# A change to a kernel

A Trainium2 kernel in Tile. Each change is traced through the code before it is run; then its result is given, and at the end why.

## The inputs

From the reference program:

~~~python
D_MODEL = 2048
BATCH = 1
SEQ = 256
DEPTH = 2
N_A_LAYERS = DEPTH // 2
N_B_LAYERS = DEPTH - N_A_LAYERS
MEM_LEN = 256
MEM_HEADS = 4
MEM_HEAD_DIM = 128
MEM_WIDTH = MEM_HEADS * MEM_HEAD_DIM
MIX_WIDTH = D_MODEL
POOL_WIDTH = MIX_WIDTH - MEM_WIDTH
POOL_WINDOWS = (2, 4, 8, 16)
N_POOL_GROUPS = len(POOL_WINDOWS)
POOL_GROUP = POOL_WIDTH // N_POOL_GROUPS
DIFF_HEAD_DIM = 64
DIFF_V_DIM = 2 * DIFF_HEAD_DIM
DIFF_HEADS = POOL_WIDTH // DIFF_V_DIM
DIFF_QK_WIDTH = DIFF_HEADS * DIFF_HEAD_DIM
DIFF_V_WIDTH = DIFF_HEADS * DIFF_V_DIM
KV_WIDTH = 2 * DIFF_QK_WIDTH + DIFF_V_WIDTH
ROPE_THETA = 500000.0
ROPE_DIM = DIFF_HEAD_DIM // 4
D_FF = 4 * D_MODEL
Q_BLOCK = 128
EPS = 1e-6
NEG_INF = -1e30
kernel_name = 'yoco_pool_diffattn_memory_hybrid'
_drawn_inputs = setup_inputs
def setup_inputs(seed: int = 0) -> dict:
    key = jax.random.key(seed)
    ks = jax.random.split(key, 20)
    f32 = jnp.float32
    def nrm(k, shape, scale):
        return jax.random.normal(k, shape, f32) * scale
    def gain(k, shape, noise=0.02):
        return 1.0 + noise * jax.random.normal(k, shape, f32)
    return {
        'x': nrm(ks[0], (BATCH, SEQ, D_MODEL), 1.0),
        'mem': nrm(ks[1], (BATCH, MEM_LEN, D_MODEL), 1.0),
        'mix_norm': gain(ks[2], (DEPTH, D_MODEL)),
        'w_in': nrm(ks[3], (DEPTH, D_MODEL, MIX_WIDTH), D_MODEL ** -0.5),
        'w_out': nrm(ks[4], (DEPTH, MIX_WIDTH, D_MODEL), 0.5 * MIX_WIDTH ** -0.5),
        'mem_norm': gain(ks[5], (DEPTH, D_MODEL)),
        'w_mem_kv': nrm(ks[6], (DEPTH, D_MODEL, 2 * MEM_WIDTH), D_MODEL ** -0.5),
        'mem_q_norm': gain(ks[7], (DEPTH, MEM_HEAD_DIM)),
        'mem_k_norm': gain(ks[8], (DEPTH, MEM_HEAD_DIM)),
        'ffn_norm': gain(ks[9], (DEPTH, D_MODEL)),
        'w_ff1': nrm(ks[10], (DEPTH, D_MODEL, D_FF), D_MODEL ** -0.5),
        'w_ff2': nrm(ks[11], (DEPTH, D_FF, D_MODEL), 0.5 * D_FF ** -0.5),
        'pool_w': nrm(ks[12], (N_A_LAYERS, N_POOL_GROUPS, POOL_GROUP, POOL_GROUP), POOL_GROUP ** -0.5),
        'pool_scale': gain(ks[13], (N_A_LAYERS, POOL_WIDTH), 0.1),
        'kv_norm': gain(ks[14], (D_MODEL,)),
        'w_kv': nrm(ks[15], (D_MODEL, KV_WIDTH), D_MODEL ** -0.5),
        'k_norm': gain(ks[16], (DIFF_HEAD_DIM,)),
        'q_norm': gain(ks[17], (N_B_LAYERS, DIFF_HEAD_DIM)),
        'diff_lambda': nrm(ks[18], (N_B_LAYERS, 4, DIFF_HEAD_DIM), 0.1),
        'subln_norm': gain(ks[19], (N_B_LAYERS, DIFF_V_DIM)),
    }
def setup_inputs(seed=0):
    import zlib
    import numpy as np
    out = dict(_drawn_inputs(seed))
    spreads = {}
    factors = {'mix_norm': 6.318,
     'mem_norm': 8.0,
     'mem_q_norm': 8.0,
     'mem_k_norm': 8.0,
     'ffn_norm': 3.539,
     'kv_norm': 8.0,
     'k_norm': 8.0,
     'q_norm': 8.0,
     'subln_norm': 8.0}
    for name, (base, spread) in spreads.items():
        noise = np.random.default_rng([zlib.crc32(name.encode()), seed]).standard_normal(out[name].shape)
        drawn = base * np.exp(spread * noise) if base else spread * noise
        out[name] = __import__('jax').numpy.asarray(drawn.astype(out[name].dtype))
    for name, factor in factors.items():
        out[name] = (out[name] * factor).astype(out[name].dtype)
    return out
~~~

## The kernel

This version passes the check below. Parts that the changes do not touch are left out, as marked.

~~~python
import math
from contextlib import ExitStack
import numpy as np
import concourse.bass as bass
import concourse.tile as tile
from concourse import mybir
from concourse._compat import with_exitstack
F32 = mybir.dt.float32
F32R = mybir.dt.float32r
BF16 = mybir.dt.bfloat16
AF = mybir.ActivationFunctionType
ALU = mybir.AluOpType
AX = mybir.AxisListType
PSUM = bass.MemoryType.PSUM
P = 128
T = 256
NK = 16
HEADS = 12
EPS = 1e-6
LAM_INIT = 0.8 - 0.6 * math.exp(-0.3)
NH = 725
NBLK = 5800
SLOTS, AHEAD, LOADS, KOFF, RAWS = 6, 3, 3, 2, 4
LAG = 4
DOWN = 36
CN = 0.5 ** (1.0 / 3.0)
LNC = math.log(CN)
G_MIX, G_MEM, G_FFN, G_KV = 0, 32, 64, 96
G_PS, G_MQ, G_MK, G_QN, G_KN, G_SUB = 112, 124, 126, 128, 129, 130
G_QR, G_KR = 131, 163
NPAR = 195
C_ID, C_MASK, C_COS, C_SIN, C_INV = 0, 128, 256, 288, 320
NCST = 336
NLAM = 256
# ... lines 35 to 42 left out
class Plan:
    def __init__(self):
        self.entries = []
        self.npos = 0
        self.jobs = []
        self.slabs = []
        self.whole = set()
    def close(self):
        prep = []
        for job in self.jobs:
            if job[0] == "N" and job[1] // 2 in self.whole:
                if job[1] % 2:
                    continue
# ... lines 56 to 58 left out
            prep.append(job)
        self.prep = prep
        self.where = {job: i for i, job in enumerate(prep)}
        self.loads = []
        self.need = {}
        for p in prep:
            if p[0] == "K":
                self.loads += [("S", p[1], 0), ("S", p[1], 1)]
            elif p[0] == "N" and p[1] % 2 == 0:
                self.loads.append(("N", p[1] // 2))
            elif p[0] == "R":
                self.loads.append(("N", p[1]))
            self.need[p] = len(self.loads) - 1
        rows = sorted(self.loads, key=lambda r: r[0] == "N" and 8 * r[1] + 8 > self.npos)
        self.row = {r: h for h, r in enumerate(rows)}
        of = {}
        pos = 0
        for what in self.entries:
            of.setdefault(pos // 8, []).append(what)
            pos += what[4]
        self.order = []
        for r in rows:
            self.order += of[r[1]] if r[0] == "N" else self.slabs[r[1]][r[2]]
class Feed:
    def __init__(self, tc, wst, wpool, rows, plan, dry):
        self.tc, self.nc, self.wst, self.wpool, self.rows = tc, tc.nc, wst, wpool, rows
        self.plan, self.dry = plan, dry
# ... lines 86 to 88 left out
        self.raw = {}
# ... lines 90 to 92 left out
        if not dry:
            self.hi = wpool.tile([P, SLOTS * 512], F32R, name="hi_ring")
            self.lo = wpool.tile([P, SLOTS * 512], F32R, name="lo_ring")
# ... lines 96 to 104 left out
                t = self.wpool.tile([P, 1024], F32, tag="raw", bufs=RAWS, name=f"raw{h}")
            else:
                t = self.rows.tile([P, 1024], F32, tag="rows", bufs=3, name=f"slab{h}")
# ... lines 108 to 129 left out
        self.at = a + n
        return a
    def _split(self, job, src, n):
# ... lines 133 to 135 left out
        if a < SLOTS:
            hi, lo = self.hi[:, a * 512 : (a + n) * 512], self.lo[:, a * 512 : (a + n) * 512]
        else:
            c = (a - SLOTS) * 512
            hi, lo = (self.extra[:, b + c : b + c + n * 512] for b in (0, 1024))
# ... lines 141 to 146 left out
    def _prepare(self, p):
        sub, add = self.nc.vector.tensor_sub, self.nc.vector.tensor_add
# ... lines 149 to 169 left out
        if p[2] == 0:
            sub(t, t, ra[:, 512:1024])
        if p[2] == 2:
            two = rb.rearrange("p (a c) -> p a c", a=2)
            add(two, t.unsqueeze(1).to_broadcast([P, 2, 512]), two)
# ... lines 175 to 177 left out
    def fill(self, job):
        i = self.plan.where[job]
        while self.pp < min(i + 1 + AHEAD, len(self.plan.prep)):
            if not self._prepare(self.plan.prep[self.pp]):
                assert self.pp > i
                break
            self.pp += 1
    def free(self, job):
        for i in self.split.pop(job)[2]:
            self.busy[i] = False
    def skip(self, what):
        if self.dry:
            self.plan.entries.append(what)
        self.pos += what[4]
    def quad(self, what):
        job = ("N", self.pos // 4)
        if self.dry:
            self.plan.entries.append(what)
            if self.pos % 4 == 0:
                self.plan.jobs.append(job)
                if self.rows_whole:
                    self.plan.whole.add(self.pos // 8)
            return Nothing(), Nothing()
        if self.pos // 8 in self.plan.whole:
# ... lines 202 to 209 left out
    def block(self, what):
        hi, lo = self.quad(what)
        s = slice(self.pos % 4 * P, self.pos % 4 * P + P)
        return hi[:, s], lo[:, s]
    def used(self, n=1):
        self.pos += n
        if self.dry:
            self.plan.npos = self.pos
        elif (self.pos - 1) // 8 in self.plan.whole:
            if self.pos % 8 == 0:
                self.free(("R", self.pos // 8 - 1))
        elif self.pos % 4 == 0:
            self.free(("N", self.pos // 4 - 1))
    def slab(self, rows):
        if self.dry:
            self.plan.slabs.append(rows)
        self.slab_no += 1
        return self.slab_no - 1
    def job(self, n, j):
        job = ("S", n, j)
        if self.dry:
            self.plan.jobs.append(job)
            return Nothing(), Nothing()
        self.fill(job)
        return self.split[job][:2]
# ... lines 235 to 259 stand in the diff
    def __getitem__(self, key):
        p, k, *rest = key
        n = NK // 2
        if isinstance(k, slice):
            h = k.start // n
            k = slice(k.start - n * h, k.stop - n * h)
        else:
            h, k = divmod(k, n)
        return self.parts[h][(p, k, *rest)]
@with_exitstack
def trunk(ctx: ExitStack, tc: tile.TileContext, *args):
# ... lines 271 to 274 left out
    program(ctx, tc, plan, False, *args)
    return plan.order
def program(ctx, tc, plan, dry, xT, memT, par, lam, cst, wst, yT):
    nc = tc.nc
    cp = ctx.enter_context(tc.tile_pool(name="cp", bufs=1))
    sp = ctx.enter_context(tc.tile_pool(name="sp", bufs=1))
    wp = ctx.enter_context(tc.tile_pool(name="wp", bufs=1))
# ... lines 282 to 287 stand in the diff
    pend = {}
    now = [0]
    def at(d, fn, rank=0):
        pend.setdefault(now[0] + d, []).append((rank, fn))
    def tick():
        now[0] += 1
        for _, fn in sorted(pend.pop(now[0], []), key=lambda r: r[0]):
            fn()
    def flush():
        while pend:
# ... lines 298 to 300 left out
    def bk(tag, name, shape=(P, 512)):
        return pp.tile(list(shape), F32, tag=tag, bufs=1, name=name)
    turnm = [0]
    def mmt(name):
        turnm[0] += 1
        return bk(f"m{(turnm[0] - 1) % 3}", name)
    def stt(out, a, s, b, op0, op1, **kw):
        nc.vector.scalar_tensor_tensor(out=out, in0=a, scalar=s, in1=b, op0=op0, op1=op1, **kw)
    param = cp.tile([P, NPAR], F32, name="param")
    const = cp.tile([P, NCST - P], F32, name="const")
    def in_halves(name):
        return Halves(
            [sp.tile([P, NK // 2, 512], F32R, tag=f"S2{i}", name=f"{name}{i}") for i in "ab"]
        )
    memraw = sp.tile([P, NK, T], F32, tag="S1", name="memraw")
    resid = sp.tile([P, NK, T], F32, name="resid")
    gmem = cp.tile([P, NK], F32, name="gmem")
    nc.scalar.dma_start(gmem, par[:, G_MEM : G_MEM + NK])
    def load_mem(k, n):
        nc.sync.dma_start(memraw[:, k : k + n, :], memT[:, k : k + n, :])
    def load_x(k, n):
        nc.sync.dma_start(resid[:, k : k + n, :], xT[:, k : k + n, :])
    load_mem(0, 1)
    if not dry:
        feed.load(1)
    load_mem(1, 1)
    if not dry:
        feed.load(2)
    load_mem(2, 2)
    if not dry:
# ... lines 331 to 333 left out
    if not dry:
        feed.load(4)
    load_mem(5, 2)
    ident = const[:, C_ID : C_ID + P]
# ... lines 338 to 348 left out
    for _ in range(9):
# ... lines 350 to 352 left out
    def rsqrt(out, mean):
# ... lines 354 to 356 left out
        nc.scalar.activation(h, l, AF.Exp, bias=lnc, scale=-0.5)
# ... lines 358 to 360 left out
        stt(t2, mean, EPS, t, ALU.add, ALU.mult)
        stt(out, t2, 3.0 * CN * CN, h, ALU.subtract, ALU.mult, reverse0=True)
    def rough(lns, n):
        w = [cp.tile([P, 16], F32, tag="w8", bufs=8, name="rc")[:, :n] for _ in range(2)]
        for c, v, kw in lns:
            nc.scalar.activation(w[0][:, c], v, AF.Ln, **kw)
        nc.scalar.activation(w[1], w[0], AF.Exp, bias=lnc, scale=-0.5)
        return w[1]
    def rsqrt_cols(out, v, h=None):
        n = v.shape[-1]
        if h is None:
            h = rough([(slice(0, n), v, {})], n)
        w = [cp.tile([P, 16], F32, tag="w8", bufs=8, name="rc")[:, :n] for _ in range(2)]
# ... lines 374 to 378 left out
    def split_gain(dst, src, g):
        nc.scalar.activation(dst[:, 0:T], src, AF.Copy, scale=g)
        stt(dst[:, T : 2 * T], src, g, dst[:, 0:T].bitcast(F32), ALU.mult, ALU.subtract)
    def split_plain(dst, src):
        nc.scalar.copy(dst[:, 0:T], src)
        nc.vector.tensor_sub(dst[:, T : 2 * T], src, dst[:, 0:T].bitcast(F32))
    def a_part(ps, w, l, n, ks, xs, first=True, last=True):
        ks = list(ks)
# ... lines 387 to 402 left out
    def c_tile(ps, w, l, n, ks, xs):
        for i, k in enumerate(ks):
            hi, lo = feed.block((w, l, k, n, 1))
# ... lines 406 to 411 left out
    def wide_step(ps, what, xs, k, i=None, w_first=False):
        i = k if i is None else i
        hi, lo = feed.quad(what)
# ... lines 415 to 425 left out
    def b_tile(ps, w, l, c, xs):
        for k in range(NK - 2):
            wide_step(ps, (w, l, k, c, 4), xs, k)
        last = range(NK - 2, NK)
# ... lines 430 to 442 left out
    def rstd_from(name):
        st = stat("st_" + name)
        parts = tp.tile([P, 2, T], F32R, tag="rowsq", bufs=1, name="parts")
# ... lines 446 to 460 left out
        col = cp.tile([P, 2], F32, tag="c_" + name, name="c_" + name)
# ... lines 462 to 465 left out
    def key_rows(ps, cols, d):
        n = 512 // d
        raw = tp.tile([P, 2, 512], F32, tag="rows", bufs=3, name="krow")
# ... lines 469 to 471 left out
            sq = tp.tile([P, 512], F32, tag="rowsq", bufs=1, name="ksq")
# ... lines 473 to 480 left out
        for t in range(2):
            rows = raw[:, t, :].rearrange("p (h d) -> p h d", d=d)
# ... lines 483 to 486 left out
        raw = tp.tile([P, 2, 512], F32, tag="rows", bufs=3, name="qrow")
# ... lines 488 to 491 left out
            sq = tp.tile([P, 512], F32, tag="rowsq", bufs=1, name="qsq")
# ... lines 493 to 511 left out
    def rope(raw, tabs):
        rows = raw.rearrange("p t (h d) -> p t h d", d=64)
# ... lines 514 to 535 left out
    def turned(raw, i, tag):
        t4 = bk(tag, "tr", (P, 2, T))
# ... lines 538 to 543 left out
    def turn_rows(raw, i, dst, g, tag=None):
        nc.scalar.activation(dst, turned(raw, i, tag or ("o" if i else "t")), AF.Copy, scale=g)
    def turn_split(raw, i, dst, g, tag=None):
        t4 = turned(raw, i, tag or ("o" if i else "t"))
# ... lines 548 to 551 left out
    held = {}
    def mem_query(src, gq, cols):
# ... lines 554 to 568 left out
        def root(st):
# ... lines 570 to 572 left out
            def scale():
                rsqrt_cols(y, v2)
                nc.vector.tensor_mul(y, y, cols[0])
# ... lines 576 to 579 left out
    def mem_head(q, y, k, v, e, pT, out, lag, tag, o_tag):
        def scores():
# ... lines 582 to 592 left out
            for t in range(2):
                nc.scalar.activation(
                    e[:, t, :], s[:, t, :], AF.Exp, bias=m[:, t : t + 1], scale=y[:, t : t + 1],
                    accum_out=z[:, t : t + 1],
                )
            def norm():
                zr = cp.tile([P, 2], F32, tag="m2", bufs=12, name="mm_rec")
                nc.vector.reciprocal(zr, z)
                for t in range(2):
                    if o_tag == "o":
                        nc.scalar.activation(
                            e[:, t, :], e[:, t, :], AF.Copy, scale=zr[:, t : t + 1]
# ... lines 605 to 607 left out
            at(2, norm)
        def turn():
            t4 = bk("t", "mt", (P, 2, T))
            for mb in range(2):
                for t in range(2):
                    nc.tensor.transpose(
                        t4[:, mb, t * P : t * P + P], e[:, t, mb * P : mb * P + P], ident
                    )
            nc.scalar.copy(pT[:, 0], t4)
            nc.vector.tensor_sub(pT[:, 1], t4, pT[:, 0].bitcast(F32))
        def pv():
# ... lines 619 to 625 left out
            nc.scalar.copy(out[:, 0:T], o)
            nc.vector.tensor_sub(out[:, T : 2 * T], o, out[:, 0:T].bitcast(F32))
        at(lag, scores, 3)
        at(lag + 4, turn, 2)
        at(lag + 8, pv, 1)
# ... lines 631 to 645 left out
    def later_square(n):
        if n == 0:
            acc["x"] = vp.tile([P, T], F32, tag="acc", bufs=1, name="acc")
            nc.scalar.activation(acc["x"], resid[:, 0, :], AF.Square)
            return
        sq = vt("later")
        nc.scalar.activation(sq, resid[:, n, :], AF.Square)
        nc.vector.tensor_add(acc["x"], acc["x"], sq)
    def resid_add(ps, n):
        nc.vector.tensor_add(resid[:, n, :], resid[:, n, :], ps[:, 0:T])
        nc.vector.tensor_add(resid[:, n, :], resid[:, n, :], ps[:, T : 2 * T])
    def resid_done(n, splits, square=True):
        for dst, g in splits:
            split_gain(dst[:, n, :], resid[:, n, :], gcol(g + n))
# ... lines 660 to 666 stand in the diff
            za = sp.tile([P, NK, 512], F32R, tag="S1", name="za0")
        zb = sp.tile([P, NK, 512], F32R, tag=tag, name=f"zb{l}")
        room = sp.tile([P, 4096], F32, tag="big", name=f"room{l}")
        feed.extra = None if dry else sp.tile([P, 2048], F32R, tag="half", name=f"slot{l}")
        feed.rows_whole = True
        pairs = [room[:, 1024 * j : 1024 * j + 1024] for j in range(3)]
# ... lines 673 to 691 stand in the diff
            y = both(i)
            u, v = y[:, :, 0:T], y[:, :, T : 2 * T]
            part = pairs[i % 3].rearrange("p (a c) -> p a c", c=P)
            a11, a21, s3, s4, a12, a22, _, s2 = (part[:, c, :] for c in range(8))
            sums = pairs[i % 3].rearrange("p (a c) -> p a c", a=2)[:, :, T : 2 * T]
            def add():
                nc.vector.tensor_add(u, u, v)
            def relu():
                nc.scalar.activation(u, u, AF.Relu)
# ... lines 701 to 711 stand in the diff
                nc.vector.tensor_sub(
                    part[:, 6:8, :], a22.unsqueeze(1).to_broadcast([P, 2, P]), part[:, 1:3, :]
# ... lines 714 to 725 stand in the diff
        def narrow(ps, w, n, ks, src):
            for j in range(0, len(ks), 2):
                two = []
# ... lines 729 to 735 stand in the diff
                    nc.tensor.matmul(
                        ps[:, T : 2 * T], lo, src(k)[:, 0:T], start=False, stop=k == ks[-1]
                    )
                if j % 4 == 2:
                    tick()
        def up_tile(j, ps):
            narrow(ps, "w_ff1", j, list(range(NK)), lambda k: xs[:, k, :])
            if j == 1:
                r2c.append(columns("x")[1])
                r2.append(rstd_from("x"))
# ... lines 746 to 752 stand in the diff
            nc.vector.tensor_mul(d, d, r2[0])
            nc.vector.tensor_add(resid[:, n, :], resid[:, n, :], d)
        def down_tile(q, n, ps):
            ks = list(range(q * NK, q * NK + NK))
            if l == 1 and q == 3 and n == 7:
                narrow(ps, "w_ff2", n, ks[:12], z)
                end = mmt("end")
                nc.scalar.copy(douts[downs[0] % 2], ps)
                add_down(n, douts[downs[0] % 2])
                for k in ks[12:]:
                    hi, lo = feed.block(("w_ff2", l, k, n, 1))
                    zk = z(k)
                    nc.tensor.matmul(end[:, 0:T], hi, zk[:, 0:T], start=k == ks[12], stop=False)
                    nc.tensor.matmul(end[:, 0:T], hi, zk[:, T : 2 * T], start=False, stop=False)
# ... lines 767 to 778 stand in the diff
            def add():
                add_down(n, dout)
                if q == 3:
                    done(n)
# ... lines 783 to 794 stand in the diff
            sides = (
                ((0, lambda: plain(0, 0)), (1, lambda: summed(0))),
                ((2, lambda: summed(3)),),
                ((3, lambda: plain(1, 0)), (4, lambda: summed(1))),
# ... lines 799 to 841 stand in the diff
                    w = (2 * h + e) % 4 * P
# ... lines 843 to 887 stand in the diff
    half = sp.tile([P, 2048], F32R, tag="half", name="half0")
    ups = [big[:, i * 816 : i * 816 + 816].rearrange("p (c t) -> p c t", c=3) for i in range(2)]
    sbs = [
        big[:, 1632 + i * 816 : 1632 + i * 816 + 816].rearrange("p (c t) -> p c t", c=3)
        for i in range(2)
    ]
    ebuf = big[:, 3264:3776].rearrange("p (a t) -> p a t", a=2)
    for u in ups:
        nc.vector.memset(u[:, :, 0:16], 0.0)
    mems = sp.tile([P, NK, 512], F32R, tag="S0", name="mems0")
# ... lines 898 to 900 left out
    def x_chunk(k):
        split_gain(xs[:, k, :], resid[:, k, :], gcol(G_MIX + k))
    def two_squares(key, src, k):
        two = src[:, k : k + 2, :].rearrange("p a t -> p (a t)")
        if k == 0:
            acc[key] = tp.tile([P, 2 * T], F32, tag="acc2", bufs=1, name="acc2")
            nc.scalar.activation(acc[key], two, AF.Square)
            return
        sq = tp.tile([P, 512], F32, tag="rowsq", bufs=1, name="sq2")
# ... lines 910 to 915 left out
    kps = [mmt("mk0") for _ in range(2)]
# ... lines 917 to 937 left out
    mem_c.extend(columns("mem"))
    pooled = sp.tile([P, NK, 512], F32R, tag="S1", name="pooled")
    mrow = key_rows(kps, mem_c, P)
    mk = half.rearrange("p (b h t) -> p b h t", b=2, h=4)
    mk = [mk[:, b] for b in range(2)]
    for i in range(2):
        at(8, lambda i=i: turn_split(mrow, 2 * i, [x[:, 2 * i : 2 * i + 2, :] for x in mk], gcol(G_MK)))
    mv = [tp.tile([P, 2, 512], F32R, tag="rows", bufs=3, name="mv0"), pooled[:, 12:14, :]]
    for t in range(2):
        g = mem_c[0][:, t : t + 1]
        nc.scalar.activation(mv[0][:, t, :], vps[t], AF.Copy, scale=g)
        stt(mv[1][:, t, :], vps[t], g, mv[0][:, t, :].bitcast(F32), ALU.mult, ALU.subtract)
    cat = sp.tile([P, NK, 512], F32R, tag="S0", name="cat0")
# ... lines 951 to 965 left out
    ps = [mmt("mq0"), bk("o", "mq0")]
# ... lines 967 to 977 left out
    mq0 = [
        tp.tile([P, 4, T], F32R, tag="rows", bufs=3, name="mq0"),
# ... lines 980 to 993 left out
    def group_u(g):
        up = ups[g % 2]
        for c in range(3):
            ps = mmt("u")
            a_part(ps, "w_in", 0, 3 * g + c, range(NK), xs)
            low = vt("u_c")
            nc.scalar.copy(low, ps[:, T : 2 * T])
            nc.vector.tensor_add(low, ps[:, 0:T], low)
            nc.vector.tensor_mul(up[:, c, 16:], low, x_r[0])
# ... lines 1003 to 1005 left out
        for i in range(g + 1):
            d = 1 << i
            lo = 2 * d - 1
            nxt = sbs[i % 2]
            steps.append((nxt[:, :, lo:], cur[:, :, lo:], cur[:, :, lo - d : 272 - d]))
            cur = nxt
        for i, (o, a, b) in enumerate(steps):
            at(i + 1, lambda o=o, a=a, b=b: nc.vector.tensor_add(o, a, b))
# ... lines 1014 to 1019 left out
        at(g + 2, mean)
        for c in range(3):
            at(g + 3 + c, lambda c=c: split_plain(pooled[:, 3 * g + c, :], res[:, c, :]))
    def group_w(g):
        for n in range(3):
            ps = bk(("n0", "n1", "o")[n], "pw")
            for i in range(3):
                hi, lo = feed.block(("pool_w", g, i, n, 1))
                x_i = pooled[:, 3 * g + i, :]
                nc.tensor.matmul(ps[:, 0:T], hi, x_i[:, 0:T], start=i == 0, stop=False)
                nc.tensor.matmul(ps[:, 0:T], hi, x_i[:, T : 2 * T], start=False, stop=False)
                nc.tensor.matmul(ps[:, 0:T], lo, x_i[:, 0:T], start=False, stop=i == 2)
# ... lines 1032 to 1035 left out
    def out_tiles(l, cat, lead, ks, fx, between):
        first = [mmt("wo") for _ in range(3)]
        for i, part in enumerate(lead):
            for n in range(3):
                a_part(first[n], "w_out", l, n, part, cat, first=i == 0, last=False)
        between()
        for n in range(NK):
            if n < 3:
                ps = first[n]
                a_part(ps, "w_out", l, n, ks, cat, first=False)
            else:
                ps = bk(f"n{n - 3}", "wo") if n < 5 else mmt("wo")
                a_part(ps, "w_out", l, n, sum(lead, []) + ks, cat)
            resid_add(ps, n)
            resid_done(n, [(fx, G_FFN + 16 * l)])
# ... lines 1051 to 1055 left out
    group_u(0)
    group_w(1)
    def last_group():
        group_w(0)
        flush()
    fx = in_halves("fx0")
    lead0 = [9, 10, 11, 6, 7, 8, 3, 4, 5, 12, 13, 14, 15]
    out_tiles(0, cat, [lead0], [0, 1, 2], fx, last_group)
    feed.skip(("w_ff1", 0, 0, 0, 4))
    down = ffn(0, fx, "S0", lambda n: None)
    mraw = {}
    def mem_again(p):
        mraw[p] = wp.tile([P, 4, T], F32, tag="raw", bufs=RAWS, name="memraw1")
        nc.sync.dma_start(mraw[p], memT[:, 4 * p : 4 * p + 4, :])
    def mem_ring(k):
        if k == 0:
            mraw["ring"] = sp.tile([P, 4, 512], F32R, tag="half", name="mring")
        split_gain(mraw["ring"][:, k % 4, :], mraw[k // 4][:, k % 4, :], gcol(G_MEM + 16 + k))
    at(DOWN - 14, lambda: mem_again(0))
    for k in range(3):
        at(DOWN - 3 + k, lambda k=k: mem_ring(k))
    at(DOWN - 2, lambda: mem_again(1))
    down()
    x_kv = in_halves("x_kv")
    for n in range(NK):
        at(2 + n, lambda n=n: resid_done(n, [(x_kv, G_KV)], False))
        at(18 + n // 2, lambda n=n: later_square(n))
    x_mx = sp.tile([P, NK, 512], F32R, tag="S0", name="x_mx")
    for n in range(NK):
        at(30 + 2 * n, lambda n=n: split_gain(x_mx[:, n, :], resid[:, n, :], gcol(G_MIX + 16 + n)))
    c1 = []
    at(28, lambda: c1.extend(columns("x")))
    kv = sp.tile([P, 4096], F32, tag="big", name="big1")
# ... lines 1089 to 1091 left out
    kps = [mmt("mk1") for _ in range(2)]
    vps = [bk(f"n{i}", "mv1") for i in range(2)]
    for k in range(NK):
        if k + 3 < NK:
            mem_ring(k + 3)
        if k in (3, 7):
            mem_again(k // 4 + 2)
        for i, ps in enumerate((kps, vps)):
            wide_step(ps, ("w_mem_kv", 1, k, i, 4), mraw["ring"], k % 4, k)
    mrow1 = key_rows(kps, mem_c, P)
    for i in range(2):
        at(
# ... lines 1104 to 1106 left out
    mv1 = tp.tile([P, 2, 512], F32, tag="rows", bufs=3, name="mv1")
    for t in range(2):
        nc.scalar.activation(mv1[:, t, :], vps[t], AF.Copy, scale=mem_c[0][:, t : t + 1])
    cat1 = sp.tile([P, NK, 512], F32R, tag="S1", name="cat1")
    halves = (slice(0, 64), slice(64, 128))
    def turn_keys(rows, i, chunk):
        t4 = turned(rows, i, "o" if i else "t")
        m, h = chunk // 6, 2 * (chunk % 6)
        for g, r in enumerate(halves):
            high, low = (
                cat1[x, h + g : h + g + 3 : 2, m * T : m * T + T] for x in (r, halves[1 - g])
            )
            nc.scalar.activation(high, t4[r], AF.Copy, scale=gcol(G_KN)[r])
            stt(low, t4[r], gcol(G_KN)[r], high.bitcast(F32), ALU.mult, ALU.subtract)
# ... lines 1121 to 1124 left out
    def pair_of_banks(c, name):
        if c % 2:
            return [bk(f"n{i}", name) for i in range(2)]
        return [mmt(name) for _ in range(2)]
    for c in range(3):
        ps = pair_of_banks(c, "k1") if c else [mmt("k1"), bk("o", "k1")]
        b_tile(ps, "w_kv", 0, c, x_kv)
        rows = key_rows(ps, c1, 64)
        rope(rows, ktab)
        for i in range(2):
            at(
                10,
                lambda i=i, c=c, rows=rows: turn_keys(rows, 2 * i, 4 * c + 2 * i),
            )
    for c in range(3):
        ps = pair_of_banks(c + 1, "v1")
        b_tile(ps, "w_kv", 0, 3 + c, x_kv)
        for t in range(2):
            nc.scalar.activation(
                vv[:, t, 512 * c : 512 * c + 512], ps[t], AF.Copy, scale=c1[0][:, t : t + 1]
            )
    att = sp.tile([P, 4096], F32, tag="S2a", name="att")
# ... lines 1147 to 1152 left out
    ab = [carve(384) for _ in range(2)]
# ... lines 1154 to 1156 left out
    def split_mem(i, src):
        for c in (0, 512):
            hi, lo = (mkv[:, i, b, c : c + 512] for b in range(2))
            nc.scalar.copy(hi, src[:, c : c + 512])
            nc.vector.tensor_sub(lo, src[:, c : c + 512], hi.bitcast(F32))
        if i:
            pT1.append(tp.tile([P, 2, 2, T], F32R, tag="rows", bufs=3, name="pT1"))
# ... lines 1164 to 1168 left out
    qodd = sp.tile([P, 4, 512], F32R, tag="half", name="qodd")
# ... lines 1170 to 1177 left out
    def turn_queries(rows, i, block, spot):
        t4 = bk(spot, "tq", (P, 2, T))
# ... lines 1180 to 1184 left out
        t4 = t4.rearrange("p m t -> p (m t)")
        if i == 0:
            for g, r in enumerate(halves):
                high, low, other = block[r, g, :], block[r, 2 + g, :], block[halves[1 - g], g, :]
# ... lines 1189 to 1195 left out
        both = wp.tile([P, 2, 512], F32R, tag="raw", bufs=RAWS, name="both")
# ... lines 1197 to 1211 left out
    def diff_head(h, q, y, lag):
# ... lines 1213 to 1216 left out
        def scores():
# ... lines 1218 to 1237 left out
            for t, s, e in ((1, s1, e1), (0, s0, e0)):
                for m in range(2):
                    c = 2 * t + m
                    nc.scalar.activation(
                        e[:, m, :], s[:, m, :], AF.Exp, bias=mx[:, c : c + 1],
                        scale=yh[:, t, m : m + 1], accum_out=z[:, c : c + 1],
# ... lines 1244 to 1254 left out
        def turn():
            dt = bk("t", "dt")
            sums = held.pop("sums", None)
            root = sums(dt[:, 384:388]) if sums else None
            for i in range(3):
                nc.tensor.transpose(dt[:, i * P : i * P + P], a[:, i * P : i * P + P], ident)
            nc.scalar.copy(aT, dt[:, 0:384])
            if root:
                root()
        osb = []
        def pv():
# ... lines 1266 to 1276 left out
            h2 = rough(
                [(slice(t, t + 1), ss[:, t : t + 1], dict(scale=1.0 / P, bias=ez[:, t : t + 1])) for t in range(2)],
                2,
            )
            def norm():
                v = cp.tile([P, 2], F32, tag="m2", bufs=12, name="o_v")
                stt(v, ss, 1.0 / P, ez, ALU.mult, ALU.add)
# ... lines 1284 to 1288 left out
                osb.append(x)
            at(1, norm)
        def back():
            f = bk("st", "o_t", (P, T))
            for t in range(2):
                nc.tensor.transpose(f[:, t * P : t * P + P], osb[0][:, t, :], ident)
            split_gain(cat1[:, h, :], f, gsub)
        at(lag, scores, 0)
        at(lag + 4, turn, -1)
        at(lag + 8, pv, -2)
        at(lag + 12, back, -1.5)
    for c in range(3):
        ps = pair_of_banks(0, "q1")
        b_tile(ps, "w_in_q", 1, c, x_mx)
        rows, v = query_rows(ps, c1, 64)
        rope(rows, qtab)
        y = query_scale(v, c1)
        for i in range(2):
# ... lines 1307 to 1309 left out
            at(
                4,
                lambda i=i, j=j, rows=rows, spot=spot: turn_queries(rows, 2 * i, qblocks[j % 2], spot),
# ... lines 1313 to 1318 left out
        ps = bk((ma, mb, mc, mb)[h], "mq1")
# ... lines 1320 to 1326 left out
    fx1 = sp.tile([P, NK, 512], F32R, tag="S0", name="fx1")
    spots = (mc, mb, "n0", "n1", ma)
    low = list(range(8))
    parts = [(0, low), (1, low), (0, [12, 8]), (1, [12, 8]), (2, low + [12, 8]), (3, low + [12, 8])]
    parts += [(n, [13, 9, 14]) for n in range(4)] + [(4, low + [12, 8, 13, 9, 14])]
    parts += [(n, [10, 15, 11]) for n in range(5)]
    opened = {}
    left = {n: NK for n in range(5)}
    for n, part in parts + [(n, range(NK)) for n in range(5, NK)]:
        first = n not in opened
        if first:
            opened[n] = bk(spots[n % 5], "wo")
        left[n] = left.get(n, NK) - len(part)
        a_part(opened[n], "w_out", 1, n, part, cat1, first=first, last=left[n] == 0)
        if left[n] == 0:
            resid_add(opened[n], n)
            if n < 5:
                at(2 + n, lambda n=n: resid_done(n, [(fx1, G_FFN + 16)]))
            else:
                resid_done(n, [(fx1, G_FFN + 16)])
    flush()
    down = ffn(1, fx1, "S1", lambda n: nc.sync.dma_start(yT[:, n, :], resid[:, n, :]))
    down()
    flush()
    assert feed.pos + 16 * feed.slab_no == NBLK, feed.pos
def _constants():
    c = np.zeros((P, NCST), np.float32)
    c[:, C_ID : C_ID + P] = np.eye(P)
    c[:, C_MASK : C_MASK + P] = np.where(np.arange(P)[None, :] > np.arange(P)[:, None], -1e30, 0.0)
    pos = np.arange(T, dtype=np.float32)
    inv = np.float32(500000.0) ** (-(np.arange(8, dtype=np.float32) * np.float32(2.0)) / np.float32(16.0))
    ang = (pos[:, None] * inv[None, :].astype(np.float32)).astype(np.float32)
    cos, sin = np.cos(ang), np.sin(ang)
    for t in range(2):
        r = slice(t * P, t * P + P)
# ... lines 1362 to 1365 left out
def _params(a):
# ... lines 1367 to 1375 left out
    for c, rows, g in ((G_QN, G_QR, a["q_norm"][0]), (G_KN, G_KR, a["k_norm"])):
# ... lines 1377 to 1379 left out
        p[:, rows : rows + 32] = np.concatenate([g[0:16], g[8:16], g[0:8]])[None]
    p[:, G_SUB] = a["subln_norm"][0]
    return p
def kernel(**inputs):
    import concourse.bacc as _bacc
    from concourse.bass_utils import run_bass_kernel_spmd as _run
    a = {k: np.asarray(v) for k, v in inputs.items()}
# ... lines 1387 to 1396 left out
    args = [
        nc.dram_tensor(n, v.shape, mybir.dt.from_np(v.dtype), kind="ExternalInput").ap()
        for n, v in arrays.items()
    ]
    args.append(nc.dram_tensor("in_w", (NH, P, 1024), F32, kind="ExternalInput").ap())
    args.append(nc.dram_tensor("out_y", (P, NK, T), F32, kind="ExternalOutput").ap())
# ... lines 1403 to 1405 left out
    mats = {n: a[n] for n in ("w_in", "w_out", "w_mem_kv", "w_ff1", "w_ff2")}
# ... lines 1407 to 1421 left out
~~~

## The check

Each version is built for the chip and then run in the instruction-level simulator with its race detector on. The run must end, and the outputs must be finite and agree with the reference within bounds. A version can fail by a data race, a semaphore race, a deadlock, NaN or inf, wrong values, a read of memory that it has not written, or a refusal by the build. The simulator fills memory that was never written with NaN and refuses most reads of bytes that still belong to an earlier tile. Tile gives a tile its slot at its first write; tiles of one tag take their slots in the order in which the code first writes them, while other ready work may be reordered; a deadlock over slots is found when the kernel is built. The race detector takes semaphore waits and drains, with what follows from them, as order. Queue order serves between TensorE's matmuls and transposes, except in the row-tile case below; on another engine it does not order a compute instruction's write after an earlier compute instruction's read, whatever the distance. It also counts as data races, when nothing orders them, two engines on one PSUM bank and 32-partition quadrant, reads included; two matmuls from different row tiles of one tiling mode into one bank and quadrant; and two Pool instructions in which different Q7 cores both read or both write the same 16 partitions, the cores being counted from each operand's start partition. A wait on an engine's compute instruction covers its earlier compute instructions. Most reads of SBUF or PSUM bytes last written under another tensor's name are refused, padding included.

## Change 1, to the kernel above

~~~diff
--- before.py
+++ after.py
@@ -235,25 +235,37 @@
     def job_used(self, n, j):
         if not self.dry:
             self.free(("S", n, j))
-def slab_plan(tiles):
+STEPS = (1, 2, 3, 4, 6, 7, 8, 10)
+NB = 24
+PHASES = (("A", 0, 7), ("B", 0, 14), ("A", 7, 21), ("B", 14, 24), ("A", 21, 32))
+RATE = 3.9
+def ffn_plan(tiles):
     ready = {}
     for t, what in enumerate(tiles):
         if what[0] == "f" and what[1] % 2:
             ready[what[1] // 2] = t + LAG
-    gaps = {}
-    t = ready[0]
-    for i in range(32):
-        t = max(t, ready[i])
-        groups = ((0,), (1, 2), (3,))
-        late = i - sum(ready[k] <= t for k in ready)
-        if late < -2 or t > len(tiles) - 12:
-            groups = ((0, 1), (2, 3))
-        if tiles[t] == ("d", 3, 0):
-            groups = ((0, 1, 2, 3),)
-        for g in groups:
-            gaps[t] = [(i, j) for j in g]
-            t += 1
-    return gaps
+    jobs = [(p, i, j) for p, (_, a, b) in enumerate(PHASES) for i in range(a, b) for j in range(4)]
+    items = []
+    credit = 0.0
+    phase = hold = 0
+    for t, what in enumerate(tiles):
+        credit = min(credit + RATE, 8.0)
+        if what == ("d", 3, 0):
+            credit = max(credit, 4.0)
+        while t >= hold and jobs and credit >= 1 and ready[jobs[0][1]] <= t:
+            p, i, j = jobs[0]
+            if p != phase:
+                items.append(("end", phase))
+                phase = p
+                hold = t + (4 if PHASES[p - 1][2] == NB else 1)
+                break
+            items.append(("s", *jobs.pop(0)))
+            credit -= 1
+            if not jobs:
+                items.append(("end", phase))
+        items.append(what)
+    assert not jobs
+    return items
 class Halves:
     def __init__(self, parts):
         self.parts = parts
@@ -282,6 +294,7 @@
     tp = ctx.enter_context(tc.tile_pool(name="tp", bufs=1))
     vp = ctx.enter_context(tc.tile_pool(name="vp", bufs=1))
     pp = ctx.enter_context(tc.tile_pool(name="pp", bufs=1, space=PSUM))
+    dp = ctx.enter_context(tc.tile_pool(name="dp", bufs=1, space=bass.MemoryType.DRAM))
     nc.scalar.preload_act_table_set("natural_log_exp_and_others")
     feed = Feed(tc, wst, wp, tp, plan, dry)
     acc = {}
@@ -660,7 +673,6 @@
         if square:
             add_square("x", resid[:, n, :], n == 0)
     def ffn(l, xs, tag, done):
-        ZS, SS = 22, 5
         if l:
             za = in_halves("za1")
         else:
@@ -673,19 +685,32 @@
         douts = [room[:, 3072 + 512 * j : 3584 + 512 * j] for j in range(2)]
         r2, r2c = [], []
         banks = []
-        made = [-1]
-        whole = [0]
-        ran = [0]
         downs = [0]
-        def zs(j, n=1):
-            s = j % ZS
-            t, s = (za, s) if s < NK else (zb, s - NK)
-            return t[:, s : s + n, :]
+        spots = [x[:, 2 * j : 2 * j + 2, :] for x in (za, zb) for j in range(8)]
+        for c in (8, 12):
+            x = resid[:, c : c + 4, :].bitcast(F32R)
+            spots.append(x.rearrange("p (a b) t -> p a (b t)", a=2))
+        spare = list(range(len(spots)))
+        zat, sat, due = {}, {}, {}
+        kept = dp.tile([P, 2048], F32, name=f"kept{l}")
+        nc.sync.dma_start(kept, resid[:, 8:16, :].rearrange("p a t -> p (a t)"))
+        def take(late=False):
+            n = len(spots) - 2 if late else len(spots)
+            s = min(x for x in spare if x < n)
+            spare.remove(s)
+            return s
+        def left(i, what):
+            due[i].remove(what)
+            if what in "AB" and not {"A", "B"} & set(due[i]):
+                spare.append(sat.pop(i))
+            if not due[i]:
+                spare.append(zat.pop(i))
+        def zs(i):
+            return spots[zat[i]]
         def z(j):
-            return zs(j)[:, 0, :]
+            return zs(j // 2)[:, j % 2, :]
         def sit(i):
-            s = ZS - NK + 2 * (i % SS)
-            return zb[:, s : s + 2, :].rearrange("p a c -> p (a c)")
+            return spots[sat[i]].rearrange("p a c -> p (a c)")
         def both(i):
             return pairs[i % 3].rearrange("p (a c) -> p a c", a=2)
         def convert(i, late):
@@ -701,11 +726,11 @@
             def square():
                 nc.scalar.activation(u, u, AF.Square)
             def high():
-                assert dry or (2 * i < ZS or downs[0] >= 8 * ((2 * i + 1 - ZS) // NK + 1)), i
-                nc.scalar.copy(zs(2 * i, 2)[:, :, 0:T], u)
+                zat[i] = take(i >= 24)
+                due[i] = ["A"] + (["B"] if i < NB else ["N"] * 8)
+                nc.scalar.copy(zs(i)[:, :, 0:T], u)
             def low():
-                whole[0] = 2 * i + 2
-                zz = zs(2 * i, 2)
+                zz = zs(i)
                 nc.vector.tensor_sub(zz[:, :, T : 2 * T], u, zz[:, :, 0:T].bitcast(F32))
             def combine():
                 nc.vector.tensor_sub(s3, a21, a11)
@@ -714,12 +739,11 @@
                 )
                 nc.vector.tensor_sub(s4, a12, s2)
             def sums_high():
-                assert dry or ran[0] > i - SS, i
+                sat[i] = take(i > 28)
                 nc.scalar.copy(sit(i)[:, 0:512].rearrange("p (a c) -> p a c", a=2), sums)
             def sums_low():
                 h, l = (sit(i)[:, c : c + 512].rearrange("p (a c) -> p a c", a=2) for c in (0, 512))
                 nc.vector.tensor_sub(l, sums, h.bitcast(F32))
-                made[0] = i
             steps = (add, relu, square, high, low, combine, sums_high, sums_low)
             for d, fn in zip(late, steps):
                 at(d, fn)
@@ -729,7 +753,6 @@
                 for k in ks[j : j + 2]:
                     two.append((k, *feed.block((w, l, k, n, 1))))
                     feed.used()
-                assert dry or w == "w_ff1" or whole[0] > ks[j + 1]
                 for k, hi, lo in two:
                     nc.tensor.matmul(ps, hi, src(k), start=k == ks[0], stop=False)
                 for k, hi, lo in two:
@@ -746,7 +769,7 @@
                 nc.scalar.activation(r2[0], r2[0], AF.Square)
             nc.scalar.copy(pairs[j // 2 % 3][:, 512 * (j % 2) : 512 * (j % 2) + 512], ps)
             if j % 2:
-                convert(j // 2, (1, 1, 2, 2, 3, 4, 5, 6) if j == 63 else (1, 2, 3, 4, 6, 7, 8, 10))
+                convert(j // 2, (1, 1, 2, 2, 3, 4, 5, 6) if j == 63 else STEPS)
         def add_down(n, dout):
             d = dout[:, 0:T]
             nc.vector.tensor_add(d, d, dout[:, T : 2 * T])
@@ -767,12 +790,16 @@
                     nc.tensor.matmul(end[:, 0:T], lo, zk[:, 0:T], start=False, stop=k == ks[-1])
                     feed.used()
                 tick()
+                for i in range(24, 32):
+                    left(i, "N")
                 rest = douts[(downs[0] + 1) % 2][:, 0:T]
                 nc.vector.tensor_mul(rest, end[:, 0:T], r2[0])
                 nc.vector.tensor_add(resid[:, n, :], resid[:, n, :], rest)
                 done(n)
                 return
             narrow(ps, "w_ff2", n, ks, z)
+            for i in range(24, 32):
+                left(i, "N")
             dout = douts[downs[0] % 2]
             downs[0] += 1
             nc.scalar.copy(dout, ps)
@@ -783,12 +810,16 @@
             at(1, add)
         def bank():
             return pp.tile([P, 512], F32, tag="st", bufs=1, name="x_bank")
-        def slab_jobs(i):
+        def slab_jobs(p, i):
+            half, begin, end = PHASES[p]
             n = feed.slab(
-                [[("w_ff2", l, 2 * i + k, c, 4) for c in (2, 3)] for k in range(2)]
+                [
+                    [("w_ff2", l, 2 * i + k, c + 2 * (half == "A"), 4) for c in range(2)]
+                    for k in range(2)
+                ]
             )
             def plain(c, t):
-                zk = z(2 * i + c)
+                zk = zs(i)[:, c, :]
                 return zk[:, t * P : t * P + P], zk[:, T + t * P : T + t * P + P]
             def summed(c):
                 return sit(i)[:, c * P : c * P + P], sit(i)[:, 512 + c * P : 512 + c * P + P]
@@ -799,43 +830,65 @@
                 ((5, lambda: plain(1, 1)), (6, lambda: summed(2))),
             )
             def run(j):
-                assert dry or made[0] >= i, i
                 hi, lo = feed.job(n, j)
                 for c, (p, a) in enumerate(sides[j]):
                     s = slice(512 * c, 512 * c + 512)
                     (ah, al), ps = a(), banks[p]
-                    nc.tensor.matmul(ps, al, hi[:, s], start=i == 0, stop=False)
+                    nc.tensor.matmul(ps, al, hi[:, s], start=i == begin, stop=False)
                     nc.tensor.matmul(ps, ah, hi[:, s], start=False, stop=False)
-                    nc.tensor.matmul(ps, ah, lo[:, s], start=False, stop=i == 31)
+                    nc.tensor.matmul(ps, ah, lo[:, s], start=False, stop=i == end - 1)
                 feed.job_used(n, j)
                 if j == 3:
-                    ran[0] = i + 1
+                    left(i, half)
             return run
         def open_banks():
             ms = [f"m{(turnm[0] + i) % 3}" for i in range(3)]
             for p, tag in enumerate((*ms, "n0", "n1", "o", "t")):
                 banks.append(bk(tag, f"p{p}"))
-        def finish_banks():
+        part = {}
+        def finish_banks(p):
+            half, begin, end = PHASES[p]
             p1, p7, p6, p2, p3, p4, p5 = banks
-            low = tp.tile([P, 2, 512], F32, tag="rows", bufs=3, name="c_a")
-            upp = tp.tile([P, 2, 512], F32, tag="rows", bufs=3, name="c_b")
-            c11, c12 = upp[:, 0, :], upp[:, 1, :]
-            u, v = low[:, 0, :], low[:, 1, :]
+            banks.clear()
+            last = p == len(PHASES) - 1
+            mine = [take(p >= 3) for _ in range(1 + last)]
+            upp, low = (
+                *(spots[x].bitcast(F32) for x in mine),
+                room[:, 3072:4096].rearrange("p (a c) -> p a c", a=2),
+            )[:2]
+            x0, x2 = upp[:, 0, :], upp[:, 1, :]
+            x3, x1 = low[:, 0, :], low[:, 1, :]
             add, sub = nc.vector.tensor_add, nc.vector.tensor_sub
-            nc.scalar.copy(u, p1)
-            nc.scalar.copy(v, p5)
-            add(c11, u, p2)
-            sub(u, u, p6)
-            add(c12, v, u)
-            add(u, u, p7)
-            add(v, v, u)
-            add(u, u, p4)
-            add(c12, c12, p3)
-            for n in range(2):
-                for t, side in enumerate((upp, low)):
-                    nc.scalar.activation(side[:, n, :], side[:, n, :], AF.Copy, scale=r2c[0][:, t : t + 1])
+            nc.scalar.copy(x0, p1)
+            nc.scalar.copy(x1, p5)
+            sub(x2, x0, p6)
+            add(x3, x2, p7)
+            add(x0, x0, p2)
+            add(x2, x2, x1)
+            add(x2, x2, p3)
+            add(x1, x1, x3)
+            add(x3, x3, p4)
+            whole = end == (32 if half == "A" else NB)
+            if begin:
+                for side, old in zip((upp, low), part.pop(half)):
+                    nc.gpsimd.dma_start(side, old, accum_op=ALU.add)
+            if not whole:
+                part[half] = []
+                for c, side in enumerate((upp, low)):
+                    to = dp.tile([P, 2, 512], F32, name=f"part{l}{p}{c}")
+                    nc.gpsimd.dma_start(to, side)
+                    part[half].append(to)
+            if not whole:
+                spare.extend(mine)
+                return
+            def scale():
+                for n in range(2):
+                    for t, side in enumerate((upp, low)):
+                        nc.scalar.activation(
+                            side[:, n, :], side[:, n, :], AF.Copy, scale=r2c[0][:, t : t + 1]
+                        )
             def turn(h):
-                c = 8 + 2 * h
+                c = 2 * h + 8 * (half == "A")
                 t4 = pp.tile([P, 2, T], F32, tag="t", bufs=1, name="ct")
                 for e in range(2):
                     n = (2 * h + e) // 4
@@ -843,45 +896,54 @@
                     for t, side in enumerate((upp, low)):
                         nc.tensor.transpose(t4[:, e, t * P : t * P + P], side[:, n, w : w + P], ident)
                 nc.vector.tensor_add(resid[:, c : c + 2, :], resid[:, c : c + 2, :], t4)
-                done(c)
-                done(c + 1)
+                if half == "A":
+                    done(c)
+                    done(c + 1)
+                if h == 3:
+                    spare.extend(mine)
+            at(8, scale)
             for h in range(4):
-                at(8 + h, lambda h=h: turn(h))
-        tiles = [("f", j) for j in range(NK)]
-        for q in range(3):
-            n = 0
-            for j in range(NK):
-                tiles.append(("f", NK * q + NK + j))
-                for _ in range((0, 2, 2, 1, 1, 1, 1)[j] if j < 7 else 0):
-                    tiles.append(("d", q, n))
-                    n += 1
-        ups = len(tiles)
-        tiles += [("d", 3, n) for n in range(8)]
-        gaps = slab_plan(tiles)
+                at(10 + h, lambda h=h: turn(h))
+        tiles = [("f", j) for j in range(4 * NK)] + [("d", 3, n) for n in range(8)]
+        items = ffn_plan(tiles)
+        ups = items.index(("d", 3, 0))
+        while items[ups - 1][0] != "f":
+            ups -= 1
         runs = {}
+        ends = [None]
         def go(part):
-            for t in part:
-                for i, j in gaps.get(t, ()):
+            for at_, what in part:
+                if what[0] == "s":
+                    p, i, j = what[1:]
                     if not banks:
                         open_banks()
-                    if i not in runs:
-                        runs[i] = slab_jobs(i)
-                    runs[i](j)
-                    if t == ups:
+                    if (p, i) not in runs:
+                        runs[p, i] = slab_jobs(p, i)
+                    runs[p, i](j)
+                    if at_ < first_down and at_ >= ups:
                         tick()
-                    if (i, j) == (31, 3):
-                        finish_banks()
-                        banks.append(None)
-                if t >= len(tiles) - 3:
+                    if (p, i, j) == (4, 29, 3):
+                        assert {16, 17} <= set(spare)
+                        back = resid[:, 8:16, :].rearrange("p a t -> p (a t)")
+                        nc.sync.dma_start(back, kept)
+                    continue
+                if what[0] == "end":
+                    finish_banks(what[1])
+                    ends[0] = True
+                    continue
+                if at_ == len(items) - 3:
                     feed.extra = None
-                ps = mmt("ff") if len(banks) != 7 else bank()
-                if tiles[t][0] == "f":
-                    up_tile(tiles[t][1], ps)
+                ps = bank() if banks or ends[0] else mmt("ff")
+                ends[0] = None
+                if what[0] == "f":
+                    up_tile(what[1], ps)
                 else:
-                    down_tile(*tiles[t][1:], ps)
-        go(range(ups))
+                    down_tile(*what[1:], ps)
+        first_down = items.index(("d", 3, 0))
+        items = list(enumerate(items))
+        go(items[:ups])
         def last():
-            go(range(ups, len(tiles)))
+            go(items[ups:])
             feed.rows_whole = False
         return last
     big = sp.tile([P, 4096], F32, tag="big", name="big0")
~~~

### Trace

**Step 1. Hunks in order.**
- `slab_plan` becomes `ffn_plan`. It gives one list of tiles, slab jobs `("s",p,i,j)` and `("end",p)` over five phases.
- A DRAM pool `dp` is added.
- In `ffn`, fixed slots give way to 18 `spots`: 8 in `za`, 8 in `zb`, 2 in `resid[:, 8:16]`. `kept` saves those resid rows.
- `high` and `sums_high` call `take`; `left` gives spots back.
- `slab_jobs` takes a half, A (tiles 8..15) or B (tiles 0..7). `finish_banks` runs per phase, parks sums in DRAM `part` tiles and adds them back with an accumulating DMA.
- `go` walks items. The line clearing `feed.extra` (tag `half`) now tests `at_ == len(items) - 3`.

**Step 2. Weight coverage.** Is every `w_ff2` block used once? A has 32 slabs and B has 24, so 56·16 = 896 blocks. Eight down tiles take k = 48..63: 8·16 = 128. The sum is 1024 = 64·16, so the final `feed.pos + 16 * feed.slab_no == NBLK` stays consistent.

**Step 3. The plan by hand.** `ready[i] = 2i+5`.
- Phase 0: A0 at t=5, A_i at 2i+5, A6 at t=17, then `end 0`, credit 4.
- Phase 1: t=18 has credit 7.9, 7 jobs. After that it is about 4 a tile. B13 waits for t=31 and leaves credit 2.6; `end 1`.
- Phase 2: t=32 has 6.5, 6 jobs. A20 waits for t=45 and leaves 1.2; `end 2`.
- Phase 3: t=46 has 5.1, 5 jobs. The 40th job is at t=55, leaving 0.2. Credit is below 1, so `end 3` falls at t=56 and `hold` is 60.
- Phase 4: 8 jobs at t=60, 3 at 61, then 4 a tile. Totals are 11, 15, 19, 23 (t=64), 27, 31, 35, 39, 43 (t=69). The 44th job, (4,31,3), is at t=70 and appends `("end",4)`.

A rounding of credit 4.0 to just under it only moves one job by a tile, and the next tile recovers it. `assert not jobs` holds.

**Step 4. Do the spots run out?** Four ticks pass per tile, so z_i is taken in tile 2i+2 and the sums in tile 2i+3.
- Before tile 18, z 0..7 and sums 0..7 make 16 of 18; B0 then frees two.
- At `end 1`, z 7..14 and sums 7..13 make 15, plus one for `mine`.
- At `end 2` it is again 15 plus one.
- The tightest place is tiles 56 to 59. z28 in tile 58 meets z 21..27, sums 21..27 and B's `mine`, 15 spots, so one below 16 remains. `mine` returns at tick 13, the first tick of tile 59, before sums 28 are taken at the fourth tick.

No `min` of an empty set arises. At (4,29,3), spots 16 and 17 can only have held z below 24, sums up to 28 or the `mine` of phases 0 to 2, all given back by then, so the assertion on them holds too.

**Step 5. Borrowed resid rows.** `kept` is written from rows 8..15 before any spot is taken, and `back` is issued before the A turns add into them. Names agree, since the spots are views of `resid`. The turns for A stand at ticks 10 to 13 after `end 4`, later in the code than the restore, and Tile orders the overlap.

**Step 6. PSUM.** Phase 3's turns use bank `t` at ticks 10..13, ending in tile 59; `open_banks` takes `t` again at t=60. `hold` closes this.

**Step 7. Matrix sums.** x2 = p1−p6, x3 = x2+p7, x0 = p1+p2, x2 += p5+p3, x1 = p5+x3, x3 += p4. The old code gave c11 = p1+p2, c12 = p5+(p1−p6)+p3, v = p5+(p1−p6+p7), u = (p1−p6+p7)+p4. These are the same four values, in `upp` (x0, x2) and `low` (x3, x1), where the old `low` was (u, v). Sums over phases add linearly before `scale`.

**Step 8. Accumulating DMA.** `nc.gpsimd.dma_start(side, old, accum_op=ALU.add)` is on the GpSimd queue, the one the Trainium skill's DMA page requires for accumulation, and nothing is cast. Its side was written by Vector and Scalar earlier and is tracked.

**Step 9. Is `feed.extra` still cleared?** The tail of the item list from step 3 is: `d5` (t=69), `("s",4,31,3)`, `("end",4)`, `d6`, `d7`. So `len(items) - 3` is the index of `("end",4)`. The loop handles that item with

`finish_banks(what[1])`, `ends[0] = True`, `continue`

before reaching `if at_ == len(items) - 3: feed.extra = None`. That line therefore never executes. The removed test, `t >= len(tiles) - 3`, fired on tiles 69, 70 and 71.

**Step 10. What follows in layer 0.** `feed.extra` remains `slot0`, tag `half`. In the same window `mem_ring(0)`, due at `DOWN - 3`, creates and first writes `mring` with tag `half`. `sp` has `bufs=1`, so `mring` waits for `slot0` to be released, that is for all its readers and writers. The feed goes on preparing weights for `w_mem_kv`; `_split` writes `self.extra[...]` whenever `a >= SLOTS`. If such a block lands there, its matmul in `wide_step` reads both `slot0` weights and `mring`. Then `mring` waits on `slot0`'s release, and that release waits on a matmul that needs `mring`: a cycle. The allocator's bound (lines 108 to 129) is left out, so whether it offers extra places whenever `extra` is set cannot be read; the passing code's explicit clearing suggests it does.

**Step 11. DRAM tags.** `to = dp.tile([P, 2, 512], F32, name=f"part{l}{p}{c}")` has no tag, with `bufs=1`. If the default tag is the variable name, and if DRAM tiles of one tag share a slot as SBUF tiles do, c=1's tile waits for c=0's, which is read only two phases later, while the phase continues on reuse of the same sides. If the given name serves as tag, each is separate. The printed lines do not decide it; either reading leaves the step 9 fault standing.

**Step 12. Weighing.** The arithmetic, spot counts, banks and restore hold. The skipped clearing is certain from the printed lines; its effect depends on the hidden allocator, and points to a slot cycle on tag `half` when layer 1's memory projection begins. The DRAM tag adds a second route to the same class. The forecast is a deadlock over slots found by the build, with a pass possible if the allocator never uses the extra places there.

Verdict before the run: it deadlocks (chance of passing: 30 in 100).

### Result

The version deadlocked.

~~~text
DeadlockException: Deadlock detected!
Tile mring_8139 (needed by I-8140, InstActivation from kernel.py::393) is waiting for a slot of tag 'half' of pool 'sp' (bufs=1); all of that tag's slots are held by slot0_2624.
Tile raw347_8243 (needed by I-8244, InstDMACopy from kernel.py::112) is waiting for a slot of tag 'raw' of pool 'wp' (bufs=4); all of that tag's slots are held by memraw1_7959, memraw1_8155, raw345_8157, raw346_8207.
If the tiles on a line above must be live at the same time, raise bufs= for their tag or give some of them another tag.
  line 1465, in kernel: with tile.TileContext(nc) as tc:
~~~

## Trying a fix

Steps 9 and 10 found this fault: `len(items) - 3` is the index of `("end",4)`, so `feed.extra` stays set. The message's `mring_8139` waits in pool `sp`, tag `half`, bufs=1, for `slot0_2624`; `raw347_8243` waits on a separate line for tag `raw`.

~~~diff
--- before.py
+++ after.py
@@ -932,5 +932,5 @@
                     ends[0] = True
                     continue
-                if at_ == len(items) - 3:
+                if what[0] == "d" and what[2] >= 5:
                     feed.extra = None
                 ps = bank() if banks or ends[0] else mmt("ff")
~~~

The test now fires on tiles 69, 70 and 71, as the removed one did, whatever slab or end items stand between them. `AHEAD` is 3, so no `w_mem_kv` weights should be prepared before it, and `slot0` can be released for `mring`. Fewer extra places remain for the last four slab jobs, but earlier jobs are freed by then. The main risk is a race or wrong value in the new spots, restore or DRAM sums, hidden so far by the build's stop. Chance of passing: 71 in 100.

The patched version was refused by the build.

~~~text
DOES NOT COMPILE: [INTERNAL_ERROR] [NCC_INLA001] Unhandled exception with message: === BIR verification failed ===
Reason: Instruction output is consumed by FP32r matmult I-2898 but is not rounded to FP32r
Instruction: I-8070
Opcode: TensorCopy
Instruction Source: (TensorCopy: I-8070)Source Kernel "kernel:"File "kernel.py",line 862
Output index: 0
Argument AP:
Access Pattern: [[8192,128],[1,512]]
Offset: 2048
Memory Location: {za0_2621}@SB<0,22560>(128x32768)#Internal DebugInfo: <za0_2621||[128, 16, 512]>
[cut]
~~~

### A second try, on top of the first

The first fault is gone: the build passes slot allocation, and a fault hidden behind it shows. `TensorCopy` I-8070 writes 512 elements at offset 2048 of `za0_2621`, which is spot 2. That is likely `nc.scalar.copy(x0, p1)`, since `upp` is `spots[x].bitcast(F32)`. FP32r matmult I-2898 reads `za0` too, and the number is lower, so the check seems to ignore order: copies and sums written to a tile that such a matmult reads must be rounded. Rounding the sums would lose their low part. The same slip would stand at spots 16 and 17 if z or sums were placed there, where F32 additions write `resid` rows that matmults would then read as F32R. A repair must keep sums out of `za` and `zb`, and z out of `resid`. `room` is F32 and has an idle pair at each end; without `mine`, z and sums peak at 16 spots.

~~~diff
--- before.py
+++ after.py
@@ -688,14 +688,8 @@
         downs = [0]
         spots = [x[:, 2 * j : 2 * j + 2, :] for x in (za, zb) for j in range(8)]
-        for c in (8, 12):
-            x = resid[:, c : c + 4, :].bitcast(F32R)
-            spots.append(x.rearrange("p (a b) t -> p a (b t)", a=2))
         spare = list(range(len(spots)))
         zat, sat, due = {}, {}, {}
-        kept = dp.tile([P, 2048], F32, name=f"kept{l}")
-        nc.sync.dma_start(kept, resid[:, 8:16, :].rearrange("p a t -> p (a t)"))
-        def take(late=False):
-            n = len(spots) - 2 if late else len(spots)
-            s = min(x for x in spare if x < n)
+        def take():
+            s = min(spare)
             spare.remove(s)
             return s
@@ -727,5 +721,5 @@
                 nc.scalar.activation(u, u, AF.Square)
             def high():
-                zat[i] = take(i >= 24)
+                zat[i] = take()
                 due[i] = ["A"] + (["B"] if i < NB else ["N"] * 8)
                 nc.scalar.copy(zs(i)[:, :, 0:T], u)
@@ -740,5 +734,5 @@
                 nc.vector.tensor_sub(s4, a12, s2)
             def sums_high():
-                sat[i] = take(i > 28)
+                sat[i] = take()
                 nc.scalar.copy(sit(i)[:, 0:512].rearrange("p (a c) -> p a c", a=2), sums)
             def sums_low():
@@ -847,14 +841,12 @@
                 banks.append(bk(tag, f"p{p}"))
         part = {}
-        def finish_banks(p):
+        def finish_banks(p, made):
             half, begin, end = PHASES[p]
             p1, p7, p6, p2, p3, p4, p5 = banks
             banks.clear()
             last = p == len(PHASES) - 1
-            mine = [take(p >= 3) for _ in range(1 + last)]
-            upp, low = (
-                *(spots[x].bitcast(F32) for x in mine),
-                room[:, 3072:4096].rearrange("p (a c) -> p a c", a=2),
-            )[:2]
+            idle = (made - 5) // 2
+            upp = both(idle)
+            low = both(idle + 1) if last else room[:, 3072:4096].rearrange("p (a c) -> p a c", a=2)
             x0, x2 = upp[:, 0, :], upp[:, 1, :]
             x3, x1 = low[:, 0, :], low[:, 1, :]
@@ -880,5 +872,4 @@
                     part[half].append(to)
             if not whole:
-                spare.extend(mine)
                 return
             def scale():
@@ -900,9 +891,7 @@
                     done(c)
                     done(c + 1)
-                if h == 3:
-                    spare.extend(mine)
-            at(8, scale)
+            scale()
             for h in range(4):
-                at(10 + h, lambda h=h: turn(h))
+                at(1 + h, lambda h=h: turn(h))
         tiles = [("f", j) for j in range(4 * NK)] + [("d", 3, n) for n in range(8)]
         items = ffn_plan(tiles)
@@ -923,11 +912,7 @@
                     if at_ < first_down and at_ >= ups:
                         tick()
-                    if (p, i, j) == (4, 29, 3):
-                        assert {16, 17} <= set(spare)
-                        back = resid[:, 8:16, :].rearrange("p a t -> p (a t)")
-                        nc.sync.dma_start(back, kept)
                     continue
                 if what[0] == "end":
-                    finish_banks(what[1])
+                    finish_banks(what[1], sum(x[0] == "f" for _, x in items[:at_]))
                     ends[0] = True
                     continue
~~~

The sums now live only in F32 `room`, and `za` and `zb` get rounded writes and low parts only, as before the change. The ends of phases 0 to 3 stand before tiles 17, 31, 45 and 56, where pairs of conversions 6, 13, 20 and 25 are idle; phase 3's turns at ticks 1 to 4 precede the copy that ends tile 56. Sixteen spots meet the recounted peaks exactly, with none spare. A miscount there, or a fault in the DRAM accumulation, remains the risk. Chance of passing: 70 in 100.

The patched version passed the check.

The run confirms that both build faults are gone and the outputs agree; the patched version was not run on a chip. It cures them, giving up the two `resid` spots, `kept` with its restore, and the later turns. No run tested the `resid` hunk alone.

Try 1's "as the removed one did" is false: that test fired at t = 93 to 95. After d5 stands one slab job, not "the last four". Try 2's "only in F32 `room`" omits the DRAM `part` tiles. Its "likely" can be settled: counted from the hunk header `+830`, line 862 of the message is `nc.scalar.copy(x0, p1)`.

## Why change 1 failed

Two rules decide the case. Tile gives a slot of a one-buffer tag to the next tile only when every accessor of the holder is done. The original kernel met this by `t >= len(tiles) - 3`, a threshold over a list that held only tiles, so nothing could skip it. Change 1 put markers in the list and made the test an equality behind a `continue`. How later feed accesses close the cycle stays in left-out lines.

The second rule comes from the build's message: an output that an FP32r matmult consumes must be rounded to FP32r. The original kept it by separation. `za` and `zb` received only rounded writes, and the bank sums stood in F32 tiles of tag `rows`. Change 1 pooled both uses in `spots`, and `.bitcast(F32)` changes how bytes are viewed, not which matmults read that tile. The slot deadlock stopped the build before this rule was tested.

On a chip. The build stops while the instructions are being ordered, so no program exists and nothing reaches a chip.

The trace in hindsight. The forecast was right. Step 9 decided it: `("end",4)` sits at the clearing index. One detail of step 9 is false: the old list held 96 tiles (64 up and 32 down), so the removed test fired at t = 93, 94 and 95, not on tiles 69, 70 and 71. The verdict does not rest on it.

Recounted: 44 jobs from t = 60 end at t = 70, and the spot counts of 15 in step 4 hold.

Step 10 rested on left-out allocator lines and offered a matmul as the link. The result settles that `mring` waits on `slot0`, but adds a queue on tag `raw` that the trace did not foresee.

Step 11's doubt is answered by the runs: the patched version keeps the untagged `part` tiles and passes, so they bring no deadlock, and the second route that step 12 counts does not exist.

The trace checked how many spots there were and who named them, but not whether F32 sums may stand in tiles that matmults read as F32R. That second fault came to light only once the first was cured.

To carry over. When a schedule of tiles becomes a mixed list with markers, recheck every test on a position in that list: an equality may land on an entry whose branch leaves before the test, and a one-buffer tag then stays in use. When buffers are pooled, check also that each use writes what the other's readers require: full F32 sums do not belong in a tile that matmults read as F32R.
